# A change to a kernel

A Trainium2 kernel in raw Bass. Each change is traced through the code before it is run; then its result is given, and at the end why.

## The inputs

From the reference program:

~~~python
D_MODEL = 1024
BATCH = 1
SEQ = 512
DEPTH = 2
GRID_W = 64
CTX_LEN = 256
HEAD_DIM = 64
ATTN_W = D_MODEL // 2
N_Q_HEADS = ATTN_W // HEAD_DIM
N_KV_HEADS = max(1, N_Q_HEADS // 4)
GQA_GROUP = N_Q_HEADS // N_KV_HEADS
KV_W = N_KV_HEADS * HEAD_DIM
ROPE_AXIS_DIM = HEAD_DIM // 2
ROPE_THETA = 10000.0
Q_BLOCK = 128
FOURIER_W = D_MODEL // 4
FOURIER_GROUPS = 4
FOURIER_GROUP_DIM = FOURIER_W // FOURIER_GROUPS
HYENA_W = D_MODEL - ATTN_W - FOURIER_W
HYENA_BANDS = 16
HYENA_EMB = 1 + 2 * HYENA_BANDS
HYENA_FILTER_W = 64
HYENA_FAST_DECAY = 0.3
HYENA_SLOW_DECAY = 1.5
HYENA_TARGET = 1e-2
MIX_W = ATTN_W + FOURIER_W + HYENA_W
Q0 = 0
K0 = ATTN_W
V0 = K0 + KV_W
F0 = V0 + KV_W
H0 = F0 + FOURIER_W
IN_W = H0 + 3 * HYENA_W
D_FF = int(math.ceil(8 * D_MODEL / 3 / 128)) * 128
NORM_EPS = 1e-6
DEPTH_2 = 1
N_HEADS_DIL = D_MODEL // (2 * HEAD_DIM)
N_HEADS_NA = D_MODEL // (2 * HEAD_DIM)
WIDTH_DIL = N_HEADS_DIL * HEAD_DIM
WIDTH_NA = N_HEADS_NA * HEAD_DIM
NA_Q_ROWS = 4
def setup_inputs(seed=0):
    out = dict(first_inputs(seed))
    for name, value in second_inputs(seed + 1).items():
        if name != "x":
            out[name + "_2"] = value
    return out
def setup_inputs(seed=0):
    import zlib
    import numpy as np
    out = dict(_drawn_inputs(seed))
    spreads = {}
    factors = {'g_q': 8.0,
     'g_k': 8.0,
     'b_hy_conv': 7.871,
     'hy_b1': 2.955,
     'hy_fr1': 8.0,
     'hy_b2': 3.051,
     'hy_fr2': 8.0,
     'b_ffn_conv': 2.693,
     'g_out_dil_2': 3.976,
     'g_out_na_2': 4.962,
     'norm_ffn_g_2': 3.495,
     'b_group_2': 8.0,
     'b_router_2': 8.0,
     'norm_final_g_2': 2.915}
    for name, (base, spread) in spreads.items():
        noise = np.random.default_rng([zlib.crc32(name.encode()), seed]).standard_normal(out[name].shape)
        drawn = base * np.exp(spread * noise) if base else spread * noise
        out[name] = jnp.asarray(drawn.astype(out[name].dtype))
    for name, factor in factors.items():
        out[name] = (out[name] * factor).astype(out[name].dtype)
    return out
~~~

## The kernel

This version passes the check below. Parts that the changes do not touch are left out, as marked.

~~~python
import math
from contextlib import ExitStack
import numpy as np
import concourse.bass as bass
from concourse import mybir
F32 = mybir.dt.float32
F32R = mybir.dt.float32r
U32 = mybir.dt.uint32
ALU = mybir.AluOpType
ACT = mybir.ActivationFunctionType
AX_X = mybir.AxisListType.X
P = 128
D = 1024
KT = D // P
TX, TC = 512, 256
T = TX + TC
DEPTH = 2
# ... lines 18 to 20 left out
FF = 2816
PAIRS = 11
CHUNKS = FF // P // PAIRS
NGRP, EPG, DEXP = 4, 4, 256
EPS = 1e-6
SCALE = HD ** -0.5
SLAB = KT * P
RING = 3
# ... lines 29 to 36 left out
IN_T, OUT_T = 14, KT
UP_T = 2 * PAIRS
FFN_SLABS = UP_T + PAIRS
FFN_TILES = UP_T + KT
LAYER_SLABS = IN_T + OUT_T + CHUNKS * FFN_SLABS
LAYER_TILES = IN_T + OUT_T + CHUNKS * FFN_TILES
# ... lines 43 to 45 left out
UNIT_SLABS = 6
# ... lines 47 to 51 left out
B2_SLAB = DEPTH * LAYER_SLABS
B2_TILE = DEPTH * LAYER_TILES
# ... lines 54 to 64 left out
    for L in range(DEPTH):
# ... lines 66 to 90 left out
V2 = DEPTH * V_LAYER
V2_MIX, V2_OUT, V2_FFN = V2, V2 + 8, V2 + 16
N_VEC = V2 + 24
MAGIC = 12582912.0
TWO_PI_HI = 6.28125
TWO_PI_LO = 2 * math.pi - TWO_PI_HI
# ... lines 97 to 102 stand in the diff
    for u in range(1, UNITS):
        order += [(u, j) for j in range(4)] + [(u - 1, 4), (u - 1, 5)]
    return order + [(UNITS - 1, 4), (UNITS - 1, 5)]
M_ORDER = moe_order()
M_AT = {key: n for n, key in enumerate(M_ORDER)}
# ... lines 108 to 110 left out
def program(nc, dram, out):
# ... lines 112 to 114 left out
    def place(nbytes):
        o = at[0]
        at[0] += (nbytes + 31) // 32 * 32
        return o
    def sb(name, shape, off, dt=F32):
        return nc.alloc_sbuf_tensor_at(name, shape, dt, offset=off)
    X_O = place(KT * T * 4)
    WRAW_O = place(RING * SLAB * 4)
    WHI_O = place(RING * SLAB * 4)
    WLO_O = place(RING * SLAB * 4)
    HHI_O = place(KT * T * 4)
    HLO_O = place(KT * T * 4)
    BIG = place(KT * T * 4 + 2 * PAIRS * T * 4)
    SCR = place(5 * T * 4)
# ... lines 129 to 134 left out
    hhi = sb("hhi", [P, KT, T], HHI_O, F32R)
    hlo = sb("hlo", [P, KT, T], HLO_O, F32R)
    ident = sb("ident", [P, P], place(P * 4))
    ones = sb("ones", [P, P], place(P * 4))
# ... lines 139 to 141 left out
    vec = sb("vec", [P, N_VEC], place(N_VEC * 4))
    mod = sb("mod", [P, DEPTH, 6 * KT, 2], place(DEPTH * 6 * KT * 2 * 4))
    mv = sb("mv", [P, DEPTH, 4, KT, 2], place(DEPTH * 4 * KT * 2 * 4))
    cs = sb("cs", [P, KT, MOD_COLS], place(KT * MOD_COLS * 4))
    turned = sb("turned", [P, 8], place(32))
    consts = sb("consts", [P, 16], place(64))
    cconv = sb("cconv", [P, UP_T, 4], place(UP_T * 16))
# ... lines 149 to 154 stand in the diff
    tok_i = sb("tok_i", [P, BLOCKS], place(32), U32)
    ss = sb("ss", [P, 2, 8], place(64))
    MROW_O = place(MOD_GROUP * P * 4)
# ... lines 158 to 160 left out
    eps_c, zero_c = consts[:, 0:1], consts[:, 1:2]
    y = sb("y", [P, KT, T], BIG)
# ... lines 163 to 176 stand in the diff
    pxf = sb("pxf", [P, 2, T], BIG + 6 * T * 4)
    pxh = sb("pxh", [P, NHY, T], BIG + 8 * T * 4)
    M0 = BIG + 14 * T * 4
    cosx = sb("cosx", [P, 2, TX], SCR)
    qsq = sb("qsq", [P, T], SCR + 2 * TX * 4)
    qrs = sb("qrs", [P, 2, T], SCR + 2 * TX * 4 + T * 4)
# ... lines 183 to 228 left out
    s2 = sb("s2", [P, 2, TX], WRAW_O + RAW3[2] * SLAB * 4)
    p2 = sb("p2", [P, 6, TX], SCR)
    rkept = sb("rkept", [P, TX], SCR + 10240)
# ... lines 232 to 257 left out
    def block_landed(b):
        return sem("blocks_in"), 16 * (BLOCK_ORDER.index(b) + 1)
    def token(b, c):
        return xs[:, b, c:c + 1] if b else meta0[:, c - D:c - D + 1]
    ps = nc.alloc_psum_tensor("ps", [P, 8, 512], F32)
    rbc = ps[:, 6:8, :].rearrange("p b n -> p (b n)")
    psf = ps[:, :, :].rearrange("p b n -> p (b n)")
    slots_d = nc.dram_tensor("slot_rows", (BLOCKS * P, ROW), F32, kind="Internal").ap()
    names = {}
    def sem(*key):
        if key not in names:
            names[key] = nc.alloc_semaphore("_".join(map(str, key)))
        return names[key]
    norms = [(L, n) for L in range(DEPTH) for n in ("premix", "postmix", "preffn", "postffn")]
    norms += [(2, "premix")]
    def nth(key):
        return norms.index(key)
    def pre_nth(key):
# ... lines 276 to 293 stand in the diff
        return mix_nth(L) + 1
    def seg_nth(L, s):
# ... lines 296 to 300 left out
    def folded(tt):
        t0, n, half = (0, tt // 2, tt % 2) if tt < TX // P else (TX, tt - TX // P, 0)
# ... lines 303 to 309 left out
    ring_used, acc_free, down_ready = sem("ring_used"), sem("acc_free"), sem("down_ready")
# ... lines 311 to 313 left out
    def bank2(t):
        return 2 * (t % 3)
# ... lines 316 to 325 left out
    segs = {T: [(0, TX, 0), (TX, TC, 1)], TX: [(0, TX, 0)]}
# ... lines 327 to 342 left out
    def halves(L):
        hv, before = [], [0]
# ... lines 345 to 390 left out
        k0, c0 = (4 * tt, TX) if tt < 2 else (4 * (tt - 2), 0)
# ... lines 392 to 396 left out
    def _(sp):
# ... lines 398 to 439 left out
        for h in range(2, NH2):
# ... lines 441 to 444 left out
            for a in range(2):
                half, src = table_half(h, a)
# ... lines 447 to 453 left out
        for n, (u, j) in enumerate(M_ORDER):
# ... lines 455 to 465 left out
            if b < NGRP:
                src = dram["w_moe"][b, UNIT_SLABS * e + j, :, :]
            else:
# ... lines 469 to 474 left out
                src = dram["w_moe"][bass.ds(g, 1), UNIT_SLABS * e + j, :, :].rearrange("a p n -> (a p) n")
            sp.dma_start(mraw2[:, n % MR, :], src).then_inc(landed[n % MR], 16)
    @block.gpsimd
    def _(pool):
        pool.memset(ones[:, :], 1.0).then_inc(sem("cs_ready"), 1)
        pool.memset(cs[:, :, 2:MOD_COLS], 0.0).then_inc(sem("cs_ready"), 1)
        add_after = {}
        for L in range(DEPTH):
            W = T if L == 0 else TX
            add_after[L * LAYER_SLABS + IN_T + OUT_T + RING - 1] = (L, "postmix"), W
            add_after[(L + 1) * LAYER_SLABS + RING - 1] = (L, "postffn"), W
        for n in range(N_SLABS):
            slot = n % RING
            pool.wait_ge(hi_split, n + 1)
            pool.tensor_tensor(wlo[:, slot, :], wraw[:, AT_W[n] % RING, :], whi[:, slot, :].bitcast(F32),
# ... lines 490 to 500 stand in the diff
                pool.wait_ge(sem("o_ready"), UNITS0 * (n // LAYER_SLABS) + 1)
                pool.dma_start(hd5[:, :, :, :], dram["hyf512"]).then_inc(sem("hfwd_in"), 16)
# ... lines 503 to 520 left out
        for tt in range(TX // P):
# ... lines 522 to 546 left out
    def _(pe):
        def slab_ready(n):
            pe.wait_ge(lo_split, n + 1)
        def tile(n, t, bank, slot, rhs, width, first=False, behind=None):
            if not first:
                pe.wait_ge(acc_free, t - 2)
            slab_ready(n)
            for k in range(KT):
                hi, lo = rhs(k)
                passes = [(wh(slot, k), hi), (wh(slot, k), lo), (wl(slot, k), hi)]
                for c0, w, b in segs[width]:
                    for q, (a, r) in enumerate(passes):
                        m = pe.matmul(ps[:, bank + b, 0:w], a, r[:, c0:c0 + w],
                                      start=k == 0 and q == 0, stop=k == KT - 1 and q == 2)
                if k == KT - 1:
                    m.then_inc(slab_done, 1)
                if behind is not None:
                    behind(k)
# ... lines 565 to 582 left out
        def first_tiles(n, t, n0, t0, rhs, widths, first, ready, before, between=None, behind=None):
# ... lines 584 to 625 left out
        def sums(src, width, first, last):
            for tt in range(width // P):
# ... lines 628 to 667 stand in the diff
                    c = MOD_COLS * (2 * z + kk)
# ... lines 669 to 680 left out
        def mod_pair(f, bank, before):
            if f % MOD_GROUP == 0:
                pe.wait_ge(sem("mod_taken"), group_nth(before))
            src = []
# ... lines 685 to 693 left out
        mod_turn(0, MOD_BANK[0])
# ... lines 695 to 701 stand in the diff
                first_pair(5)
# ... lines 703 to 708 left out
        def h_rhs(k):
# ... lines 710 to 718 stand in the diff
                n = arg_nth(L, z, r)
# ... lines 720 to 966 left out
            for s in range(OUT_T):
                if s < sum(EARLY_OUT[L]):
                    early_tile_end(bank2(T0 + IN_T + s), (S0 + IN_T + s) % RING, h_rhs, W, sem("hy_out"), 4 * L)
                else:
                    tile(S0 + IN_T + s, T0 + IN_T + s, bank2(T0 + IN_T + s), (S0 + IN_T + s) % RING, h_rhs, W)
                if L == 0 and s in OUT_PAIRS:
                    q = OUT_PAIRS.index(s)
# ... lines 974 to 983 stand in the diff
                            sem("h_ready"), KT * pre_nth((L, "preffn")))
                for s in range(2, UP_T):
# ... lines 986 to 1003 stand in the diff
                    pe.wait_ge(sem("xt_taken"), c - 1)
                for q in range(4):
                    m = pe.transpose(ps[:, XT_BANK[c % 2], q * P:q * P + P],
                                     x[:, 4 * (c % 2) + q, (c // 2) * P:(c // 2) * P + P], ident[:, :])
                m.then_inc(sem("xt_done"), 1)
        pe.wait_ge(acc_free, B2_TILE + IN2_T)
        pe.wait_ge(sem("qk_lo"), 5 * DEPTH + 16)
# ... lines 1011 to 1083 left out
        for tt in (0, 1):
            row_part(tt, 0)
        slab_ready(O0 + 1)
        for tt in (0, 1):
# ... lines 1088 to 1096 left out
        for tt in range(4):
# ... lines 1098 to 1100 left out
        for tt in range(4):
            row_part(tt, 3).then_inc(sem("row_done") if tt < 3 else slab_done, 1)
        slab_ready(O0 + 4)
        for tt in range(4):
# ... lines 1105 to 1126 left out
        for tt in range(TX // P):
# ... lines 1128 to 1150 left out
        for tt in range(4):
# ... lines 1152 to 1181 left out
        def gate_up(u):
# ... lines 1183 to 1187 left out
            for j in range(4):
# ... lines 1189 to 1195 left out
                for kk in range(2):
                    k = 2 * j + kk
                    col = slice(kk * 512, kk * 512 + 512)
# ... lines 1199 to 1230 left out
    def _(act):
        def split(n):
            if n < N_SLABS:
                act.wait_ge(*in_ring(AT_W[n]))
                if n >= RING:
                    act.wait_ge(slab_done, n - 2)
                act.activation(whi[:, n % RING, :], wraw[:, AT_W[n] % RING, :], ACT.Copy).then_inc(hi_split, 1)
        def split_in(i, step, n):
            landing, count = in_ring(AT_W[n])
            act.wait_ge(landing, i * (16 * step // RING) + count)
            act.wait_ge(slab_done, i * FFN_SLABS + (n - 2))
            act.activation(whi[:, n % RING, :], wraw[:, AT_W[n] % RING, :], ACT.Copy).then_inc(hi_split, 1)
# ... lines 1243 to 1285 stand in the diff
                m.then_inc(sem("full_ready"), 1)
                if between is not None:
# ... lines 1288 to 1290 left out
        def rows(group, bank):
            act.wait_ge(sem("mod_used"), 2 * group_nth(group) + 2)
            act.wait_ge(sem("mod_turned"), group_nth(group))
            act.activation(mrow[:, :], ps[:, bank, :], ACT.Copy).then_inc(sem("mod_rows"), 1)
        act.wait_ge(consts_in, 16 * N_CONST)
        for k in range(KT):
            if k >= 2:
                act.wait_ge(sem("ysq_used"), k - 1)
            act.activation(ysq[:, k % 2, :], x[:, k, :], ACT.Square).then_inc(sem("ysq_ready"), 1)
        act.wait_ge(sem("mod_used"), 2)
        act.activation(mrow[:, :], ps[:, MOD_BANK[0], :], ACT.Copy).then_inc(sem("mod_rows"), 1)
# ... lines 1302 to 1311 left out
        def mods(L, a, b):
            return (lambda k, s: mv[:, L, a, k, s:s + 1]), (lambda k, s: mod[:, L, b * KT + k, s:s + 1])
        for L in range(DEPTH):
# ... lines 1315 to 1322 stand in the diff
            act.dma_start(fl5[:, :, :, :], dram["four512"]).then_inc(sem("ftab_in"), 16)
            act.dma_start(wfo[:, :, :], dram["w_four"][L]).then_inc(sem("ftab_in"), 16)
# ... lines 1325 to 1354 left out
            for s in range(IN_T):
# ... lines 1356 to 1368 left out
                src = psf[:, b * 512:b * 512 + w]
# ... lines 1370 to 1377 left out
                else:
                    t = s - 8
                    v = V_HYC + L * V_LAYER + 4 * t
                    act.activation(pxh[:, t, 0:w], src, ACT.Identity, bias=vec[:, v + 3:v + 4],
                                   scale=vec[:, v + 1:v + 2]).then_inc(sem("hyc_mid"), 1)
# ... lines 1383 to 1459 left out
            for i in range(2, max(shares) + 1, 2):
# ... lines 1461 to 1469 left out
                for z in (i, i + 1):
                    if z in shares and shares[z][4] and steps[shares[z][1]][7]:
                        j, _, q0, k0 = steps[shares[z][1]][:4]
# ... lines 1473 to 1519 left out
            for s in range(OUT_T):
                if s == OUT_T - 1:
                    load_sqrt()
                act.wait_ge(slab_done, S0 + IN_T + s + 1)
                b = bank2(T0 + IN_T + s)
                if s >= 2:
                    act.wait_ge(sem("ysq_used"), (KT - 1) * mix_nth(L) + s - 1)
                act.activation(ysq[:, s % 2, 0:W], psf[:, b * 512:b * 512 + W], ACT.Square)\
                   .then_inc(sem("ysq_ready"), 1)
                act.activation(y[:, s, 0:W], psf[:, b * 512:b * 512 + W], ACT.Copy).then_inc(acc_free, 1)
                if s < OUT_T - 1:
                    split(S0 + IN_T + s + RING)
                if L == 0 and s in OUT_PAIRS[1::2]:
                    q = OUT_PAIRS.index(s) // 2
# ... lines 1534 to 1540 stand in the diff
                act.wait_ge(sem("ysq_ready"), i * KT + KT * ffn_nth(L))
                act.activation(consts[:, 15:16], zero_c, ACT.Silu)
                for p in range(PAIRS):
                    for z in range(2):
                        s = 2 * p + z
                        b = bank2(G0 + s)
# ... lines 1547 to 1549 left out
                        if s == 0:
                            act.wait_ge(sem("cconv_ready"), i + (L * CHUNKS + 1))
                        act.activation(up[:, p % 2, z, 0:W], psf[:, b * 512:b * 512 + W], ACT.Identity,
                                       bias=cconv[:, s, 3:4], scale=cconv[:, s, 1:2]).then_inc(sem("up_mid"), 1)
# ... lines 1554 to 1558 left out
                    act.wait_ge(sem("gate_ready"), i * PAIRS + (L * CHUNKS * PAIRS + p + 1))
                    if p:
                        act.wait_ge(sem("act_ready"), i * PAIRS + (L * CHUNKS * PAIRS + p))
                    elif L:
                        act.wait_ge(sem("act_ready"), i * PAIRS + (L * CHUNKS * PAIRS))
                    act.activation(sil[:, 0:W], up[:, p % 2, 0, 0:W], ACT.Silu).then_inc(sem("silu_done"), 1)
                    act.wait_ge(sem("prod_ready"), i * PAIRS + (L * CHUNKS * PAIRS + p + 1))
                    act.activation(ahi[:, p, 0:W], sil[:, 0:W], ACT.Copy).then_inc(sem("ahi_ready"), 1)
                for o in range(KT):
# ... lines 1568 to 1571 left out
                    act.wait_ge(acc_free, i * FFN_TILES + (G0 + UP_T + o + 1))
                    if o >= 2:
# ... lines 1574 to 1583 stand in the diff
                act.dma_start(table(h)[half, :], src).then_inc(sem("tab_in", 0), 16)
        for s in range(IN2_T):
            n, t = B2_SLAB + s, B2_TILE + s
            if s >= 2:
                split(n + RING)
# ... lines 1589 to 1593 left out
            if s % 12 < 8:
                act.wait_ge(acc_free, t + 1)
                act.activation(qkh[:, 8 * (s // 12) + s % 12, :], px2[:, s, :], ACT.Copy,
                               scale=-SCALE if s % 12 < 4 else 1.0)\
# ... lines 1598 to 1642 left out
        for tt in range(TX // P):
# ... lines 1644 to 1708 left out
        y_squares(BLOCKS - 1)
# ... lines 1710 to 1736 stand in the diff
                if k < KT:
                    if k >= 2:
                        dve.wait_ge(sem("full_ready"), KT * pre_nth(key) + k - 1)
                    dve.tensor_tensor(nt[:, k % 2, 0:width], src[:, k, 0:width], rbc[:, 0:width], ALU.mult)\
                       .then_inc(sem("scaled_ready"), 1)
                if k >= 1:
                    if width == T:
                        dve.wait_ge(sem("scaled_ready"), KT * pre_nth(key) + k)
                        dve.tensor_scalar(nfull[:, (k - 1) % 2, TX:T], nt[:, (k - 1) % 2, TX:T], afn(k - 1, 1), bfn(k - 1, 1),
                                          ALU.mult, ALU.add)
                        dve.drain()
                    dve.wait_ge(sem("full_ready"), KT * pre_nth(key) + k)
                    dve.tensor_tensor(hlo[:, k - 1, 0:width], nfull[:, (k - 1) % 2, 0:width],
                                      hhi[:, k - 1, 0:width].bitcast(F32), ALU.subtract)\
# ... lines 1751 to 1775 stand in the diff
                                         ALU.mult, ALU.add)
            dve.drain()
            for c0, w, b in segs[width]:
# ... lines 1779 to 1782 left out
        def mods(L, a, b):
            return (lambda k, s: mv[:, L, a, k, s:s + 1]), (lambda k, s: mod[:, L, b * KT + k, s:s + 1])
        def bias(group, bank, part):
# ... lines 1786 to 1794 left out
        def gains(L, q, k0=0, k1=KT):
            g, mt, plus = ((V_GPM, 1, 1.0), (V_GQM, 2, 0.0), (V_GPF, 4, 1.0), (V_GQF, 5, 0.0))[q]
            g += L * V_LAYER
            for s in range(2):
                m = dve.scalar_tensor_tensor(mv[:, L, q, k0:k1, s], mod[:, L, mt * KT + k0:mt * KT + k1, s], plus,
                                             vec[:, g + k0:g + k1], ALU.add, ALU.mult)
            return m
        def first_mods(k):
            for q in (k // 2, k // 2 + 1):
                bias(q, MOD_BANK[q], mod_columns(MOD_PART[q]))
            gains(0, 0, k, k + 4).then_inc(sem("mv_ready"), 1)
# ... lines 1806 to 1817 stand in the diff
                dve.reciprocal(qrs[:, j % 2, 0:w], qrs[:, j % 2, 0:w])
                dve.drain()
                g = V0 + (V_GK if j == 0 else V_GQ)
                dve.scalar_tensor_tensor(pxq[:, IN_DST[j], 0:w], pxq[:, IN_DST[j], 0:w], vec[:, g:g + 1],
# ... lines 1822 to 1843 left out
            def filter_taps(z, q):
                n, last = tile_nth(L, z) + q, q == hsegs[L][z][2] - 1
                dst, total = (hpm, hpg)[z], hsum[z]
# ... lines 1847 to 1973 left out
            for i in range(2, max(shares) + 1, 2):
# ... lines 1975 to 1986 left out
                for z in (i, i + 1):
                    if z in shares and shares[z][4] and steps[shares[z][1]][7]:
                        j, _, q0, k0 = steps[shares[z][1]][:4]
# ... lines 1990 to 2018 left out
            for s, c0, nt_ in hsegs[L]:
# ... lines 2020 to 2028 left out
                for c in range(2):
                    dve.wait_ge(sem("hy_hi"), 2 * seg_nth(L, s) + c + 1)
                    dve.tensor_tensor(hlo[:, 6 + c, c0:c0 + w], hub[:, c, c0:c0 + w],
# ... lines 2032 to 2045 stand in the diff
                dve.drain()
# ... lines 2047 to 2058 left out
            with dve.Fori(0, CHUNKS) as i:
                dve.wait_ge(acc_free, i * FFN_TILES + G0)
# ... lines 2061 to 2065 left out
                for p in range(PAIRS):
                    for z in range(2):
                        s = 2 * p + z
                        dve.wait_ge(sem("up_mid"), i * UP_T + (2 * B + s + 1))
                        shifts(up[:, p % 2, z, :], bank2(G0 + s), W, cconv[:, s, 0:1], cconv[:, s, 2:3])\
                            .then_inc(acc_free, 1)
# ... lines 2072 to 2078 left out
                       .then_inc(sem("prod_ready"), 1)
                    dve.wait_ge(sem("ahi_ready"), i * PAIRS + (B + p + 1))
# ... lines 2081 to 2086 stand in the diff
                            mod_columns_of_c(i, len(COL_UP) + q)
                    b = bank2(G0 + UP_T + o)
                    if o < KT - 1:
                        dve.wait_ge(down_ready, i * (KT - 1) + (L * CHUNKS * (KT - 1) + o + 1))
                    else:
                        dve.wait_ge(slab_done, i * FFN_SLABS + (F0 + FFN_SLABS))
# ... lines 2093 to 2102 stand in the diff
                dve.wait_ge(sem("full_ready"), KT * pre_nth((2, "premix")) + k + 1)
# ... lines 2104 to 2116 stand in the diff
            dve.wait_ge(slab_done, n + 1)
            dve.tensor_tensor(px2[:, s, :], ps[:, bank2(t), :], rkept[:, :], ALU.mult).then_inc(acc_free, 1)
# ... lines 2119 to 2184 left out
        for tt in range(TX // P):
# ... lines 2186 to 2202 left out
        for tt in range(TX // P):
# ... lines 2204 to 2258 left out
        before = ps[:, 2, 0:16].rearrange("p (t g) -> p t g", g=NGRP)
# ... lines 2260 to 2289 left out
        for tt in range(TX // P):
# ... lines 2291 to 2400 left out
    row, col = (tok // 64).astype(f), (tok % 64).astype(f)
# ... lines 2402 to 2406 left out
    tt = {0: np.linspace(0.0, 1.0, TX, dtype=f), 1: np.linspace(0.0, 1.0, TC, dtype=f)}
# ... lines 2408 to 2417 left out
    for L in (TX, TC):
# ... lines 2419 to 2428 left out
    for s, L in ((0, TX), (1, TC)):
# ... lines 2430 to 2472 left out
    parts, vec = [], np.zeros((P, N_VEC), np.float32)
    for L in range(DEPTH):
# ... lines 2475 to 2522 left out
def kernel(**inputs):
# ... lines 2524 to 2527 left out
    dram = {n: nc.dram_tensor(f"in_{n}", a.shape, F32, kind="ExternalInput").ap() for n, a in arrays.items()}
# ... lines 2529 to 2532 left out
~~~

## The check

Each version is built for the chip and then run in the instruction-level simulator with its race detector on. The run must end, and the outputs must be finite and agree with the reference within bounds. A version can fail by a data race, a semaphore race, a deadlock, NaN or inf, wrong values, a read of memory that it has not written, or a refusal by the build. The simulator fills memory that was never written with NaN and refuses most reads of bytes that still belong to an earlier tile.

## Change 1, to the kernel above

~~~diff
--- before.py
+++ after.py
@@ -97,6 +97,7 @@
 PI_IN = 3.1415925
 TABW = 3 * P + TX
 SUMS = 504
+CROSS = (488, 496)
 XT_BANK = (5, 1)
 def moe_order():
     order = [(0, j) for j in range(4)]
@@ -149,6 +150,9 @@
     stat = sb("stat", [P, 4, 4], place(64))
     rnorm = sb("rnorm", [P, 2, 2], place(16))
     rcol = sb("rcol", [P, T // P], place(T // P * 4))
+    rcol2 = sb("rcol2", [P, T // P], place(T // P * 4))
+    scol = sb("scol", [P, 2, T // P], place(2 * T // P * 4))
+    g2 = sb("g2", [P, KT, 2], place(KT * 2 * 4))
     goh = sb("goh", [P, TX // P, NGRP], place(64))
     slot_i = sb("slot_i", [P, TX // P], place(32), U32)
     gid_i = sb("gid_i", [1, 4], place(32), U32)
@@ -163,14 +167,16 @@
     ACT_O = BIG + KT * T * 4
     ahi = sb("ahi", [P, PAIRS, T], ACT_O, F32R)
     alo = sb("alo", [P, PAIRS, T], ACT_O + PAIRS * T * 4, F32R)
-    nsq = sb("nsq", [P, 2, T], ACT_O)
+    rdiag2 = sb("rdiag2", [P, T // P, P], ACT_O)
+    xy = sb("xy", [P, T], ACT_O + T * 4)
     rdiag = sb("rdiag", [P, T // P, P], ACT_O + 2 * T * 4)
     nt = sb("nt", [P, 2, T], ACT_O + 3 * T * 4)
     nfull = sb("nfull", [P, 2, T], ACT_O + 5 * T * 4)
-    nrow = sb("nrow", [P, 256], ACT_O + 7 * T * 4)
     up = sb("up", [P, 2, 2, T], SCR)
     ysq = sb("ysq", [P, 2, T], SCR)
     yacc = sb("yacc", [P, T], SCR + 2 * T * 4)
+    xacc = sb("xacc", [P, T], SCR + 3 * T * 4)
+    gacc = sb("gacc", [P, T], SCR + 4 * T * 4)
     sil = sb("sil", [P, T], SCR + 4 * T * 4)
     pxq = sb("pxq", [P, NQT + 2, T], BIG)
     PXK, PXV = NQT, NQT + 1
@@ -276,18 +282,10 @@
         return [k for k in norms if k[1][:4] != "post"].index(key)
     def post_nth(key):
         return [k for k in norms if k[1][:4] == "post"].index(key)
-    def pool_adds(key):
-        return KT if key == (DEPTH - 1, "postffn") else 5
-    def added(key, k):
-        n = post_nth(key)
-        return (sem("x_ready"), 5 * n + k + 1) if k < pool_adds(key) else (sem("x_late"), 3 * n + k - 4)
+    def following(key):
+        return norms[norms.index(key) + 1]
     def sum_nth(key):
         return 0 if key == norms[0] else 1 + post_nth(key)
-    def token_parts(width):
-        w = 256 if width == T else P
-        return w, [c * w % width for c in range(4)]
-    def sq_nth(key):
-        return pre_nth(key) - 1
     def mix_nth(L):
         return 1 + (1 + CHUNKS) * L
     def ffn_nth(L):
@@ -490,11 +488,10 @@
                                ALU.subtract).then_inc(lo_split, 1)
             if n in add_after:
                 key, W = add_after[n]
-                for k in range(pool_adds(key)):
+                for k in range(KT):
                     pool.wait_ge(sem("y_gated"), KT * post_nth(key) + k + 1)
                     pool.tensor_tensor(x[:, k, 0:W], x[:, k, 0:W], y[:, k, 0:W], ALU.add).then_inc(sem("x_ready"), 1)
                 if key[1] == "postmix":
-                    pool.wait_ge(sem("x_late"), 3 * post_nth(key) + 3)
                     pool.drain()
                     pool.memset(y[:, :, 0:W], 0.0).then_inc(sem("y_clear"), 1)
             if n in (IN_T + RING - 1, LAYER_SLABS + IN_T + RING - 1):
@@ -628,40 +625,34 @@
                 m = pe.matmul(ps[:, 7, SUMS + tt:SUMS + tt + 1], src[:, tt * P:tt * P + P], ones[:, 0:1],
                               start=first and tt == 0, stop=last and tt == width // P - 1)
             return m
-        def squares(key, width):
-            for k in range(KT):
-                square(key, width, k, 2)
-            turn_squares(key, width)
-        def square(key, width, k, bank):
-            w, parts = token_parts(width)
-            pe.wait_ge(sem("sq_ready"), (KT + 1) * sq_nth(key) + k + 1)
-            for c, t0 in enumerate(parts):
-                m = pe.matmul(ps[32 * c:32 * c + 32, bank, 0:w], ones[:, 0:32], nsq[:, k % 2, t0:t0 + w],
-                              start=k == 0, stop=k == KT - 1)
-            m.then_inc(sem("sq_used"), 1)
-        def turn_squares(key, width):
-            w, _ = token_parts(width)
-            pe.wait_ge(sem("sq_ready"), (KT + 1) * sq_nth(key) + KT + 1)
-            for tt in range(width // P):
-                c, t0 = tt * P // w, tt * P % w
-                m = pe.matmul(ps[:, 7, SUMS + tt:SUMS + tt + 1], nrow[:, t0:t0 + P], ident[:, 32 * c:32 * c + 1],
-                              start=True, stop=True)
-            m.then_inc(sem("sq_used"), 1)
         def summed_squares(key, width, stage):
             pe.wait_ge(sem("ysum_ready"), sum_nth(key) + 1)
             sums(yacc, width, True, False)
             pe.wait_ge(sem("ysq_ready"), KT * stage + KT)
             sums(ysq[:, (KT - 1) % 2, :], width, False, True).then_inc(sem("ysum_used"), 1)
-        def spread(key, width):
-            rd = rdiag[:, :, :].rearrange("p t n -> p (t n)")
+        def cross_sums(key, width):
+            pe.wait_ge(sem("xsum_ready"), post_nth(key) + 1)
+            for c, src in zip(CROSS, (xacc, gacc)):
+                for tt in range(width // P):
+                    m = pe.matmul(ps[:, 7, c + tt:c + tt + 1], src[:, tt * P:tt * P + P], ones[:, 0:1],
+                                  start=True, stop=True)
+            m.then_inc(sem("xsum_used"), 1)
+        def spread(key, width, bank, diag):
+            rd = diag[:, :, :].rearrange("p t n -> p (t n)")
             half = width // 2
             for z in range(2):
                 pe.wait_ge(sem("rdiag_ready"), 2 * nth(key) + z + 1)
                 for c0, w, b in segs[width]:
                     a, e = max(c0, z * half), min(c0 + w, z * half + half)
                     if a < e:
-                        m = pe.matmul(ps[:, 6 + b, a - c0:e - c0], ones[:, :], rd[:, a:e], start=True, stop=True)
+                        m = pe.matmul(ps[:, bank + b, a - c0:e - c0], ones[:, :], rd[:, a:e], start=True, stop=True)
             m.then_inc(sem("r_ready"), 1)
+        def norm_pair(post, width, stage, t):
+            summed_squares(post, width, stage)
+            cross_sums(post, width)
+            spread(post, width, 6, rdiag)
+            pe.wait_ge(acc_free, t)
+            spread(following(post), width, bank2(t - 1), rdiag2)
         def mod_sums(src, q, bank, last, done):
             for z, slab in enumerate(src):
                 for kk in range(2):
@@ -695,7 +686,7 @@
         first_pair(3)
         summed_squares((0, "premix"), T, 0)
         mod_turn(1, MOD_BANK[1])
-        spread((0, "premix"), T)
+        spread((0, "premix"), T, 6, rdiag)
         def late_mods(k):
             if k == 2:
                 first_pair(4)
@@ -710,9 +701,6 @@
             return hhi[:, k, :], hlo[:, k, :]
         for L in range(DEPTH):
             S0, T0 = L * LAYER_SLABS, L * LAYER_TILES
-            if L:
-                squares((L, "premix"), T)
-                spread((L, "premix"), T)
             first_tiles(S0, T0, S0, T0, h_rhs, [in_width(L, 0), in_width(L, 1)], L == 0,
                         sem("h_ready"), KT * pre_nth((L, "premix")), late_mods if L == 0 else None)
             def filter_arg(z, r):
@@ -974,10 +962,7 @@
                     mod_pair(MOD_GROUP * OUT_G + 2 * q, 6 + q // 2, OUT_G)
                 if L == 0 and s in (3, 6):
                     mod_turn(OUT_G + s // 6, 6 + s // 6)
-            summed_squares((L, "postmix"), W, mix_nth(L))
-            spread((L, "postmix"), W)
-            squares((L, "preffn"), W)
-            spread((L, "preffn"), W)
+            norm_pair((L, "postmix"), W, mix_nth(L), T0 + IN_T + OUT_T)
             F0, G0 = S0 + IN_T + OUT_T, T0 + IN_T + OUT_T
             with pe.Fori(0, CHUNKS) as i:
                 first_tiles(i * FFN_SLABS + F0, i * FFN_TILES + G0, F0, G0, h_rhs, [W, W], False,
@@ -986,18 +971,13 @@
                     tile(i * FFN_SLABS + (F0 + s), i * FFN_TILES + (G0 + s), bank2(G0 + s), (F0 + s) % RING, h_rhs, W)
                 down(i * FFN_SLABS + (F0 + UP_T), i * FFN_TILES + (G0 + UP_T), F0 + UP_T, G0 + UP_T,
                      lambda k: (ahi[:, k, :], alo[:, k, :]), W, i * PAIRS + L * CHUNKS * PAIRS)
-            summed_squares((L, "postffn"), W, ffn_nth(L) + CHUNKS - 1)
-            spread((L, "postffn"), W)
-        def late_rms(k):
-            if k == 3:
-                turn_squares((2, "premix"), TX)
-            if k == KT - 1:
-                spread((2, "premix"), TX)
+            norm_pair((L, "postffn"), W, ffn_nth(L) + CHUNKS - 1, T0 + LAYER_TILES)
         first_tiles(B2_SLAB, B2_TILE, B2_SLAB, B2_TILE, h_rhs, [TX, TX], False,
-                    sem("h_ready"), KT * pre_nth((2, "premix")), None, lambda k: square((2, "premix"), TX, k, 3))
+                    sem("h_ready"), KT * pre_nth((2, "premix")))
         for s in range(2, IN2_T):
-            tile(B2_SLAB + s, B2_TILE + s, bank2(B2_TILE + s), (B2_SLAB + s) % RING, h_rhs, TX, False,
-                 late_rms if s == 2 else None)
+            if s == 2:
+                pe.wait_ge(sem("r_kept"), 1)
+            tile(B2_SLAB + s, B2_TILE + s, bank2(B2_TILE + s), (B2_SLAB + s) % RING, h_rhs, TX)
             if s < 10:
                 c = s - 2
                 if c >= 2:
@@ -1243,43 +1223,28 @@
         def rms(key, width):
             act.activation(rcol[:, 0:width // P], ps[:, 7, SUMS:SUMS + width // P], ACT.Sqrt, bias=eps_c, scale=1.0 / D)\
                .then_inc(sem("std_ready"), 1)
-        def norm_stats(key, width, post):
-            for k, b in enumerate((0, 1, 2, 3, 5, 4, 6, 7)):
-                act.wait_ge(*added(post, b))
-                if k >= 2:
-                    act.wait_ge(sem("sq_used"), (KT + 1) * sq_nth(key) + k - 1)
-                act.activation(nsq[:, k % 2, 0:width], x[:, b, 0:width], ACT.Square)\
-                   .then_inc(sem("sq_ready"), 1)
-            act.wait_ge(sem("sq_used"), (KT + 1) * sq_nth(key) + KT)
-            w, _ = token_parts(width)
-            act.activation(nrow[:, 0:w], ps[:, 2, 0:w], ACT.Copy).then_inc(sem("sq_ready"), 1)
-            act.wait_ge(sem("sq_used"), (KT + 1) * sq_nth(key) + KT + 1)
-            rms(key, width)
+        def paired_rms(post, width):
+            key = following(post)
+            act.wait_ge(sem("scol_ready"), post_nth(post) + 1)
+            act.activation(rcol2[:, 0:width // P], scol[:, 0, 0:width // P], ACT.Sqrt, bias=eps_c, scale=1.0 / D)\
+               .then_inc(sem("std_ready"), 1)
         def load_sqrt():
             act.activation(consts[:, 15:16], zero_c, ACT.Sqrt)
         def summed_rms(key, width):
             act.wait_ge(sem("ysum_used"), sum_nth(key) + 1)
             rms(key, width)
-        def unnormed(key, width, ready, before, gain, bank):
+        def unnormed(width, ready, before, gain):
             for k in range(KT):
                 act.wait_ge(ready, before + k + 1)
                 act.activation(hhi[:, k, 0:width], x[:, k, 0:width], ACT.Copy, scale=gain(k)).then_inc(sem("full_ready"), 1)
-                if k >= 2:
-                    act.wait_ge(sem("sq_used"), (KT + 1) * sq_nth(key) + k - 1)
-                act.activation(nsq[:, k % 2, 0:width], x[:, k, 0:width], ACT.Square).then_inc(sem("sq_ready"), 1)
-            act.wait_ge(sem("sq_used"), (KT + 1) * sq_nth(key) + KT)
-            w, _ = token_parts(width)
-            act.activation(nrow[:, 0:w], ps[:, bank, 0:w], ACT.Copy).then_inc(sem("sq_ready"), 1)
-            split(B2_SLAB + RING)
-            act.wait_ge(sem("sq_used"), (KT + 1) * sq_nth(key) + KT + 1)
-            rms(key, width)
-            split(B2_SLAB + RING + 1)
         def norm_apply(key, width, afn, bfn, between=None):
             for k in range(KT):
                 act.wait_ge(sem("scaled_ready"), KT * pre_nth(key) + k + 1)
                 if k >= 2:
                     act.wait_ge(sem("h_ready"), KT * pre_nth(key) + k - 1)
                 act.activation(nfull[:, k % 2, 0:TX], nt[:, k % 2, 0:TX], ACT.Identity, bias=bfn(k, 0), scale=afn(k, 0))
+                if width == T and key != norms[0]:
+                    act.activation(nfull[:, k % 2, TX:T], nt[:, k % 2, TX:T], ACT.Identity, bias=bfn(k, 1), scale=afn(k, 1))
                 for c0, w, b in segs[width]:
                     m = act.activation(hhi[:, k, c0:c0 + w], nt[:, k % 2, c0:c0 + w], ACT.Identity,
                                        bias=bfn(k, b), scale=afn(k, b))
@@ -1315,8 +1280,6 @@
             S0, T0 = L * LAYER_SLABS, L * LAYER_TILES
             if L == 0:
                 act.wait_ge(sem("mv_ready"), 1)
-            else:
-                norm_stats((L, "premix"), T, (L - 1, "postffn"))
             norm_apply((L, "premix"), T, *mods(L, 0, 0), late_rows if L == 0 else None)
             act.wait_ge(sem("h_ready"), KT * pre_nth((L, "premix")) + KT)
             act.dma_start(cosx[:, :, :], dram["rope"]).then_inc(sem("rope_in"), 16)
@@ -1534,7 +1497,7 @@
                     rows(OUT_G + q, 6 + q)
             summed_rms((L, "postmix"), W)
             split(S0 + IN_T + OUT_T - 1 + RING)
-            norm_stats((L, "preffn"), W, (L, "postmix"))
+            paired_rms((L, "postmix"), W)
             norm_apply((L, "preffn"), W, *mods(L, 2, 3))
             F0, G0 = S0 + IN_T + OUT_T, T0 + IN_T + OUT_T
             with act.Fori(0, CHUNKS) as i:
@@ -1574,10 +1537,12 @@
                         act.wait_ge(sem("ysq_used"), i * (KT - 1) + ((KT - 1) * ffn_nth(L) + o - 1))
                     act.activation(ysq[:, o % 2, 0:W], y[:, o, 0:W], ACT.Square).then_inc(sem("ysq_ready"), 1)
             summed_rms((L, "postffn"), W)
-        unnormed((2, "premix"), TX, sem("x_ready"), 5 * post_nth((1, "postffn")),
-                 lambda k: vec[:, V2_MIX + k:V2_MIX + k + 1], 3)
+            paired_rms((L, "postffn"), W)
+        unnormed(TX, sem("x_ready"), KT * post_nth((1, "postffn")), lambda k: vec[:, V2_MIX + k:V2_MIX + k + 1])
         act.wait_ge(sem("r_ready"), nth((2, "premix")) + 1)
-        act.activation(rkept[:, :], rbc[:, 0:TX], ACT.Copy).then_inc(sem("r_kept"), 1)
+        act.activation(rkept[:, :], ps[:, bank2(B2_TILE - 1), 0:TX], ACT.Copy).then_inc(sem("r_kept"), 1)
+        split(B2_SLAB + RING)
+        split(B2_SLAB + RING + 1)
         def load_table(h):
             for a in range(2):
                 half, src = table_half(h, a)
@@ -1710,27 +1675,51 @@
         y_std(BLOCKS - 1, BLOCKS)
     @block.vector
     def _(dve):
-        def inverse_rms(key, width):
+        def inverse_rms(key, width, col, diag):
             dve.wait_ge(sem("std_ready"), nth(key) + 1)
             n = width // P
-            dve.reciprocal(rcol[:, 0:n], rcol[:, 0:n])
+            dve.reciprocal(col[:, 0:n], col[:, 0:n])
             dve.drain()
             for z in range(2):
                 t0, h = z * n // 2, n // 2
-                dve.tensor_tensor(rdiag[:, t0:t0 + h, :], ident[:, :].unsqueeze(1).to_broadcast([P, h, P]),
-                                  rcol[:, t0:t0 + h].unsqueeze(2).to_broadcast([P, h, P]), ALU.mult)\
+                dve.tensor_tensor(diag[:, t0:t0 + h, :], ident[:, :].unsqueeze(1).to_broadcast([P, h, P]),
+                                  col[:, t0:t0 + h].unsqueeze(2).to_broadcast([P, h, P]), ALU.mult)\
                    .then_inc(sem("rdiag_ready"), 1)
-            dve.wait_ge(sem("r_ready"), nth(key) + 1)
         def add_squares(k, before, width):
             dve.wait_ge(sem("ysq_ready"), before + (k + 1))
             if k == 0:
                 m = dve.tensor_copy(yacc[:, 0:width], ysq[:, 0, 0:width])
             else:
                 m = dve.tensor_tensor(yacc[:, 0:width], yacc[:, 0:width], ysq[:, k % 2, 0:width], ALU.add)
-            m.then_inc(sem("ysq_used"), 1)
+            return m
+        def add_cross(k, L, gate, width, tmp):
+            for c0, w, b in segs[width]:
+                a, q = gacc[:, c0:c0 + w], ysq[:, k % 2, c0:c0 + w]
+                if k == 0:
+                    m = dve.tensor_scalar(a, q, g2[:, k, b:b + 1], None, ALU.mult)
+                else:
+                    m = dve.scalar_tensor_tensor(a, q, g2[:, k, b:b + 1], a, ALU.mult, ALU.add)
+            if k < KT - 1:
+                m.then_inc(sem("ysq_used"), 1)
+            dve.tensor_tensor(tmp, y[:, k, 0:width], x[:, k, 0:width], ALU.mult)
+            dve.drain()
+            for c0, w, b in segs[width]:
+                a, q = xacc[:, c0:c0 + w], tmp[:, c0:c0 + w]
+                if k == 0:
+                    m = dve.tensor_scalar(a, q, mv[:, L, gate, k, b:b + 1], None, ALU.mult)
+                else:
+                    m = dve.scalar_tensor_tensor(a, q, mv[:, L, gate, k, b:b + 1], a, ALU.mult, ALU.add)
+            dve.drain()
+            if k == KT - 1:
+                m.then_inc(sem("xsum_ready"), 1)
+        def gate_squares(L, gate):
+            dve.drain()
+            dve.tensor_tensor(g2[:, :, :], mv[:, L, gate, :, :], mv[:, L, gate, :, :], ALU.mult)
             dve.drain()
         def norm_dve(key, src, width, afn, bfn, between=None):
-            inverse_rms(key, width)
+            inverse_rms(key, width, rcol, rdiag)
+            dve.tensor_copy(scol[:, 0, 0:width // P], ps[:, 7, SUMS:SUMS + width // P])
+            dve.wait_ge(sem("r_ready"), nth(key) + 1)
             if between is not None:
                 between(0)
             for k in range(KT + 1):
@@ -1751,25 +1740,49 @@
                        .then_inc(sem("h_ready"), 1)
                 if between is not None and k == 4:
                     between(4)
-        def post_norm(key, L, gate, width, low=None):
-            inverse_rms(key, width)
-            def add(k):
-                dve.tensor_tensor(x[:, k, 0:width], x[:, k, 0:width], y[:, k, 0:width], ALU.add)\
-                   .then_inc(sem("x_late"), 1)
-            for k in range(KT if low is None else KT + 3):
+        def pair_stats(post, width):
+            inverse_rms(post, width, rcol, rdiag)
+            n = width // P
+            r1, total, t = rcol[:, 0:n], scol[:, 0, 0:n], scol[:, 1, 0:n]
+            dve.wait_ge(sem("xsum_used"), post_nth(post) + 1)
+            dve.tensor_tensor(t, ps[:, 7, CROSS[1]:CROSS[1] + n], r1, ALU.mult)
+            dve.drain()
+            dve.scalar_tensor_tensor(t, ps[:, 7, CROSS[0]:CROSS[0] + n], 2.0, t, ALU.mult, ALU.add)
+            dve.drain()
+            dve.tensor_tensor(t, t, r1, ALU.mult)
+            dve.drain()
+            dve.tensor_tensor(total, total, t, ALU.add)
+            dve.drain()
+            dve.tensor_scalar(total, total, 0.0, None, ALU.max).then_inc(sem("scol_ready"), 1)
+            inverse_rms(following(post), width, rcol2, rdiag2)
+            dve.wait_ge(sem("r_ready"), nth(post) + 1)
+        def gated(key, L, gate, width, k):
+            for c0, w, b in segs[width]:
+                m = dve.scalar_tensor_tensor(y[:, k, c0:c0 + w], y[:, k, c0:c0 + w], mv[:, L, gate, k, b:b + 1],
+                                             rbc[:, c0:c0 + w], ALU.mult, ALU.mult)
+            m.then_inc(sem("y_gated"), 1)
+        def norm_pair(post, L, gate, width, t):
+            pair_stats(post, width)
+            pre = following(post)
+            r2 = psf[:, bank2(t - 1) * 512:bank2(t - 1) * 512 + width]
+            before = KT * pre_nth(pre)
+            for k in range(KT + 3):
                 if k < KT:
-                    for c0, w, b in segs[width]:
-                        m = dve.scalar_tensor_tensor(y[:, k, c0:c0 + w], y[:, k, c0:c0 + w], mv[:, L, gate, k, b:b + 1],
-                                                     rbc[:, c0:c0 + w], ALU.mult, ALU.mult)
-                    m.then_inc(sem("y_gated"), 1)
-                if low is not None and k >= 3:
-                    low(k - 3)
-                if pool_adds(key) < KT and k >= 6:
-                    dve.drain()
-                    add(k - 1)
-            if pool_adds(key) < KT:
-                add(KT - 1)
-            dve.drain()
+                    gated(post, L, gate, width, k)
+                if 2 <= k < KT + 2:
+                    q = k - 2
+                    if q == 0:
+                        dve.wait_ge(sem("r_ready"), nth(pre) + 1)
+                    dve.wait_ge(sem("x_ready"), KT * post_nth(post) + q + 1)
+                    if q >= 2:
+                        dve.wait_ge(sem("full_ready"), before + q - 1)
+                    dve.tensor_tensor(nt[:, q % 2, 0:width], x[:, q, 0:width], r2, ALU.mult)\
+                       .then_inc(sem("scaled_ready"), 1)
+                if k >= 3:
+                    q = k - 3
+                    dve.wait_ge(sem("full_ready"), before + q + 1)
+                    dve.tensor_tensor(hlo[:, q, 0:width], nfull[:, q % 2, 0:width], hhi[:, q, 0:width].bitcast(F32),
+                                      ALU.subtract).then_inc(sem("h_ready"), 1)
         def shifts(dst, bank, width, w0, w2):
             for c0, w, b in segs[width]:
                 dve.scalar_tensor_tensor(dst[:, c0 + 1:c0 + w], ps[:, bank + b, 0:w - 1], w0, dst[:, c0 + 1:c0 + w],
@@ -1806,12 +1819,14 @@
             dve.drain()
         dve.wait_ge(consts_in, 16 * N_CONST)
         for k in range(KT - 1):
-            add_squares(k, 0, T)
+            add_squares(k, 0, T).then_inc(sem("ysq_used"), 1)
+            dve.drain()
         dve.drain().then_inc(sem("ysum_ready"), 1)
         for L in range(DEPTH):
             S0, T0 = L * LAYER_SLABS, L * LAYER_TILES
             V0 = L * V_LAYER
-            norm_dve((L, "premix"), x, T, *mods(L, 0, 0), first_mods if L == 0 else None)
+            if L == 0:
+                norm_dve((L, "premix"), x, T, *mods(L, 0, 0), first_mods)
             def head_norm(j):
                 w = in_width(L, j)
                 dve.wait_ge(sem("qstd_ready"), 5 * L + j + 1)
@@ -2032,14 +2047,20 @@
                                       hhi[:, 6 + c, c0:c0 + w].bitcast(F32), ALU.subtract).then_inc(sem("hy_out"), 1)
             if L == 0:
                 gains(L, 1)
-            for s in range(OUT_T - 1):
-                add_squares(s, KT * mix_nth(L), W)
+            gate_squares(L, 1)
+            for s in range(OUT_T):
+                if s < OUT_T - 1:
+                    add_squares(s, KT * mix_nth(L), W)
+                else:
+                    dve.drain().then_inc(sem("ysum_ready"), 1)
+                    dve.wait_ge(sem("ysq_ready"), KT * mix_nth(L) + KT)
+                dve.wait_ge(acc_free, T0 + IN_T + s + 1)
+                add_cross(s, L, 1, W, xy[:, 0:W])
                 if L == 0 and s in (3, 6):
                     bias(OUT_G + s // 6, 6 + s // 6, mod_columns(OUT_G + s // 6))
-            dve.drain().then_inc(sem("ysum_ready"), 1)
-            gains(L, 3 if L else 2)
-            post_norm((L, "postmix"), L, 1, W)
-            norm_dve((L, "preffn"), x, W, *mods(L, 2, 3))
+                if s == OUT_T - 2:
+                    gains(L, 3 if L else 2)
+            norm_pair((L, "postmix"), L, 1, W, T0 + IN_T + OUT_T)
             F0, G0 = S0 + IN_T + OUT_T, T0 + IN_T + OUT_T
             def mod_columns_of_c(i, n):
                 landing, count = in_ring(AT_C[n])
@@ -2081,6 +2102,10 @@
                     dve.tensor_tensor(alo[:, p, 0:W], sil[:, 0:W], ahi[:, p, 0:W].bitcast(F32), ALU.subtract)\
                        .then_inc(sem("act_ready"), 1)
                 dve.wait_ge(sem("y_clear"), L + 1)
+                if L == 0:
+                    gains(L, 3)
+                gate_squares(L, 3)
+                tmp = psf[:, 3072:3072 + W]
                 for o in range(KT):
                     if L == 0:
                         for q in range(len(COL_DOWN) * o // KT, len(COL_DOWN) * (o + 1) // KT):
@@ -2093,10 +2118,13 @@
                     dve.tensor_tensor(y[:, o, 0:W], y[:, o, 0:W], psf[:, b * 512:b * 512 + W], ALU.add)\
                        .then_inc(acc_free, 1)
                     if o:
+                        dve.drain()
                         add_squares(o - 1, i * KT + KT * ffn_nth(L), W)
+                        add_cross(o - 1, L, 3, W, tmp)
             dve.drain().then_inc(sem("ysum_ready"), 1)
+            dve.wait_ge(sem("ysq_ready"), KT * (ffn_nth(L) + CHUNKS))
+            add_cross(KT - 1, L, 3, W, tmp)
             if L == 0:
-                gains(L, 3)
                 for q in range(3):
                     gains(L + 1, q)
             def unnormed_low(k):
@@ -2104,13 +2132,20 @@
                 dve.scalar_tensor_tensor(hlo[:, k, 0:TX], x[:, k, 0:TX], vec[:, V2_MIX + k:V2_MIX + k + 1],
                                          hhi[:, k, 0:TX].bitcast(F32), ALU.mult, ALU.subtract)\
                    .then_inc(sem("h_ready"), 1)
-            post_norm((L, "postffn"), L, 3, W, unnormed_low if L else None)
+            if L == 0:
+                norm_pair((L, "postffn"), L, 3, W, T0 + LAYER_TILES)
+            else:
+                pair_stats((L, "postffn"), W)
+                for k in range(KT + 3):
+                    if k < KT:
+                        gated((L, "postffn"), L, 3, W, k)
+                    if k >= 3:
+                        unnormed_low(k - 3)
         def qk_low(s):
             dve.wait_ge(sem("qk_hi"), 5 * DEPTH + 8 * (s // 12) + s % 12 + 1)
             dve.scalar_tensor_tensor(px2r[:, s, :], px2[:, s, :], -SCALE if s % 12 < 4 else 1.0,
                                      qkh[:, 8 * (s // 12) + s % 12, :].bitcast(F32), ALU.mult, ALU.subtract)\
                .then_inc(sem("qk_lo"), 1)
-        inverse_rms((2, "premix"), TX)
         dve.wait_ge(sem("r_kept"), 1)
         for s in range(IN2_T):
             n, t = B2_SLAB + s, B2_TILE + s
~~~

### Trace

1. The hunks in order.
- CROSS = (488, 496): columns of bank 7, beside SUMS = 504.
- New SBUF: rcol2, scol, g2 (small); rdiag2 at ACT_O; xy at ACT_O+T*4; xacc and gacc at SCR+3T*4 and SCR+4T*4. nsq and nrow go.
- Pool adds all KT tiles of x; the semaphore x_late goes.
- PE: square, turn_squares and late_rms go. cross_sums, spread with a bank argument, and norm_pair come in.
- ACT: norm_stats becomes paired_rms. unnormed is shortened. norm_apply also writes nfull's context half.
- DVE: add_cross, gate_squares, pair_stats, gated and norm_pair come in. norm_dve copies the sums into scol. The FFN loop gets gains(L, 3), and tmp = psf[:, 3072:3072+W].

2. Arithmetic. With r the post norm's inverse rms and g the gate, the new row sum is Sx + 2r·Σ(g·x·y) + r²·Σ(g²y²). pair_stats forms t = gacc sum·r1, then 2·xacc sum + t, then times r1, and adds it to total. The signs and powers agree. total begins as the x² sum copied in norm_dve and is carried through the four pairs; L=1 uses four of its six columns. The drains separate each dependent pair.

3. Is the FFN accumulation restarted per chunk? CHUNKS = 22/11 = 2. In each trip add_cross runs k = 0..6, and k == 0 overwrites gacc and xacc, so trip 1 discards the partial y of trip 0. k = 7 runs after the loop. ysq_used rises 7 per trip, as `i * (KT - 1)` expects. xsum_ready rises only at k = 7, once per pair.

4. Overlays. T*4 = 3072 bytes. xacc lies on up[:,1,1] and gacc on sil. Can ACT write up[:,1,1] in trip 1 while DVE still adds xacc of trip 0? ACT writes p = 1 after waiting for gate_ready of p = 0; DVE reaches that work only after its add_cross(6). sil is written after the same wait. rdiag2 and xy lie in ahi[0] and ahi[1], which ACT rewrites only after prod_ready in the FFN, past the spreads. rkept (SCR+10240..12288) overlaps xacc (9216..12288), but ACT writes rkept after r_ready of (2, premix), behind PE's cross_sums in PE order. These close.

5. r2 in bank2(t-1). PE waits `pe.wait_ge(acc_free, t)`, so the last tile there has been consumed. The next user is tile t+2. It follows first_tiles, which needs all eight h_ready of that norm; DVE's last read of r2 (q = 7) precedes the last h_ready. For (2, premix) the explicit `pe.wait_ge(sem("r_kept"), 1)` holds tile s = 2.

6. Counts. nth grows by one per norm: post and following take successive std_ready, rdiag_ready (2 each) and r_ready values on PE, ACT and DVE alike. x_ready is KT per post norm on Pool, ACT and DVE. Pool's y memset follows all its own adds and a drain; y_gated puts DVE's writes first. y_clear is waited for before the FFN reads x and y.

7. Deadlock? Pool's last add needs hi_split of B2_SLAB+2, which ACT issues within the FFN split-ahead, before unnormed. The split of B2_SLAB+RING now stands behind r_kept, and only tile s = 3 needs that slab. PE's spread for rkept is issued before first_tiles. In norm_pair, DVE's q = 0 waits for x_ready of tile 0, whose y_gated came two trips earlier. No cycle shows.

8. gains(L, 3) now runs in both trips for L = 0, before the down-phase mod columns. Which columns fill mod part 5, and when, is in lines left out; no verdict rests on it.

9. Bank 7, first place: norm_dve. inverse_rms raises rdiag_ready twice and no longer waits for r_ready. Then comes `dve.tensor_copy(scol[:, 0, 0:width // P], ps[:, 7, SUMS:SUMS + width // P])`, and only after it the r_ready wait. PE's spread((0,"premix"), T, 6, rdiag) is released by rdiag_ready. With half = 384, z = 0 writes bank 6 0:384; z = 1 writes bank 6 384:512 and then bank 7 0:256. Does anything hold that bank 7 write until the copy is done? No semaphore is raised by the copy. The columns, 504:510 against 0:256, are disjoint, but the Trainium skill's PSUM page says that two engines in one bank and quadrant at once collide even on disjoint columns, with an error and wrong data. The copy is short, so overlap in time is possible rather than certain here.

10. Second place: pair_stats with W = T (L = 0). DVE raises rdiag_ready for post, then reads bank 7 at 496 and 488 after xsum_used. PE, having issued cross_sums, proceeds to spread(post), whose third matmul writes bank 7 0:256. Again nothing orders DVE's reads before it.

11. Third place: after ysum_used ACT's rms reads bank 7 at 504, while PE may go straight into cross_sums writing 488 and 496. PE waits only for xsum_ready from DVE, which says nothing of ACT's read.

12. Fourth place, the densest. tmp covers psf 3072:3840 for W = 768, that is bank 6 and bank 7 0:256. After the loop: `dve.drain().then_inc(sem("ysum_ready"), 1)`, then a wait on ysq_ready, then add_cross(7), which writes and reads tmp. PE's summed_squares starts sums(yacc) on ysum_ready and writes bank 7 504:510; then ACT reads them. DVE's tmp traffic and PE's six column sums are released by the same point, with no edge between them. Overlap in time is likely.

13. Did the removed code have this? It raised std_ready, then rdiag_ready, then waited for r_ready at once, and turn_squares came after every x add, hence after every rbc read. Bank 7 was handed over strictly in those printed lines. The added accesses break that.

14. Legality. DVE fp32 writes and reads of PSUM are allowed. Each added instruction has at most one PSUM tensor input: tmp with xacc in SBUF, CROSS columns with SBUF r1 or t, and x with r2. cross_sums uses start=True on closed groups, so cleared bits harm nothing.

15. Weighing. Byte-level ordering, counts, overlays and arithmetic close. What remains open is bank 7 shared by PE with DVE and ACT without ordering, met first in the opening norm and most plainly at the end of the L = 0 FFN. If the race check works by bank, a data race is the forecast; if it compares only bytes, the version would probably pass.

Verdict before the run: it fails with a data race (chance of passing: 42 in 100).

### Result

The version failed with a data race.

~~~text
PsumBankConflict: PSUM bank conflict (core 0): PE WRITE(ps) and the earlier DVE READ(ps) both use PSUM bank 7, partitions 0-31, and nothing orders them: the earlier instruction is DVE instruction #11 and engine PE is only synchronized with DVE instructions through #10.
Prior Instruction I-15396 : DVE TensorCopy out=[dt.float32@scol_72_set:[[12, 128], [1, 6]]] in=[dt.float32@ps_set+4088:[[4096, 128], [1, 6]]] 
Current Instruction I-2147 :  PE Matmult out=[dt.float32@ps_set+3584:[[4096, 128], [1, 256]]] in=[dt.float32@rdiag_86_set+512:[[768, 128], [1, 256]], dt.float32@ones_58_set:[[128, 128], [1, 128]]] start_tensor_calc=True stop_tensor_calc=True tile_size=(128, 128) tile_position=(0, 0)  update:S[r_ready]++1
~~~

## Trying a fix

Step 9 found this fault: DVE's `TensorCopy` (#11, into `scol`) reads bank 7, while PE's `Matmult` updating `r_ready` is ordered only through #10, the second `rdiag_ready` increment. Steps 10 to 12 name the same slip in `pair_stats`, `cross_sums` and the last `add_cross`; all are mended.

~~~diff
--- before.py
+++ after.py
@@ -633,4 +633,5 @@
         def cross_sums(key, width):
             pe.wait_ge(sem("xsum_ready"), post_nth(key) + 1)
+            pe.wait_ge(sem("std_ready"), nth(key) + 1)
             for c, src in zip(CROSS, (xacc, gacc)):
                 for tt in range(width // P):
@@ -1676,9 +1677,11 @@
     @block.vector
     def _(dve):
-        def inverse_rms(key, width, col, diag):
+        def inverse_rms(key, width, col, diag, take=None):
             dve.wait_ge(sem("std_ready"), nth(key) + 1)
             n = width // P
             dve.reciprocal(col[:, 0:n], col[:, 0:n])
             dve.drain()
+            if take is not None:
+                take()
             for z in range(2):
                 t0, h = z * n // 2, n // 2
@@ -1718,6 +1721,6 @@
             dve.drain()
         def norm_dve(key, src, width, afn, bfn, between=None):
-            inverse_rms(key, width, rcol, rdiag)
-            dve.tensor_copy(scol[:, 0, 0:width // P], ps[:, 7, SUMS:SUMS + width // P])
+            inverse_rms(key, width, rcol, rdiag,
+                        lambda: dve.tensor_copy(scol[:, 0, 0:width // P], ps[:, 7, SUMS:SUMS + width // P]))
             dve.wait_ge(sem("r_ready"), nth(key) + 1)
             if between is not None:
@@ -1742,12 +1745,13 @@
                     between(4)
         def pair_stats(post, width):
-            inverse_rms(post, width, rcol, rdiag)
             n = width // P
             r1, total, t = rcol[:, 0:n], scol[:, 0, 0:n], scol[:, 1, 0:n]
-            dve.wait_ge(sem("xsum_used"), post_nth(post) + 1)
-            dve.tensor_tensor(t, ps[:, 7, CROSS[1]:CROSS[1] + n], r1, ALU.mult)
-            dve.drain()
-            dve.scalar_tensor_tensor(t, ps[:, 7, CROSS[0]:CROSS[0] + n], 2.0, t, ALU.mult, ALU.add)
-            dve.drain()
+            def take_cross():
+                dve.wait_ge(sem("xsum_used"), post_nth(post) + 1)
+                dve.tensor_tensor(t, ps[:, 7, CROSS[1]:CROSS[1] + n], r1, ALU.mult)
+                dve.drain()
+                dve.scalar_tensor_tensor(t, ps[:, 7, CROSS[0]:CROSS[0] + n], 2.0, t, ALU.mult, ALU.add)
+                dve.drain()
+            inverse_rms(post, width, rcol, rdiag, take_cross)
             dve.tensor_tensor(t, t, r1, ALU.mult)
             dve.drain()
@@ -2122,7 +2126,7 @@
                         add_squares(o - 1, i * KT + KT * ffn_nth(L), W)
                         add_cross(o - 1, L, 3, W, tmp)
-            dve.drain().then_inc(sem("ysum_ready"), 1)
             dve.wait_ge(sem("ysq_ready"), KT * (ffn_nth(L) + CHUNKS))
             add_cross(KT - 1, L, 3, W, tmp)
+            dve.drain().then_inc(sem("ysum_ready"), 1)
             if L == 0:
                 for q in range(3):
~~~

DVE's bank 7 reads now precede `rdiag_ready`, PE's `cross_sums` waits for ACT's `std_ready`, and the last `tmp` work precedes `ysum_ready`. No cycle arises: `xsum_used` needs no diagonal, and `std_ready` needs only `ysum_used`. Counts and space stay the same. The remaining risks were hidden by the first stop: `gains(L, 3)` inside the loop, `xy` overlaying left-out buffers, and accuracy of the derived sum. Chance of passing: 66 in 100.

The patched version passed the check.

The patched version passed, which confirms the handover of bank 7 as a whole; it was not run on a chip. It cures the fault and keeps the change. At L = 1 `tmp` and the spread of the post norm stay in bank 6, so the order of `take_cross` before `rdiag_ready` and that of `tmp` before `ysum_ready` are not needed there. No run tested the mends for steps 10 to 12 alone. The forecast's "DVE's bank 7 reads now precede `rdiag_ready`" holds for the SUMS and CROSS columns; `gated` still reads `rbc` after `r_ready`.

## Why change 1 failed

The rule that decides is bank and quadrant, not bytes: the check's message and the Trainium skill's PSUM page both give it, so disjoint columns of one bank do not help. Before the change no DVE read of bank 7 stood between `rdiag_ready` and the `r_ready` wait that ended `inverse_rms`. A chip is exposed too: the page says that overlapping accesses raise `PSUM_COLLISION` and mostly corrupt the read. Actual overlap here was not run.

The trace in hindsight. Step 9 decided it. The result settles the doubt in step 15: the check works by bank and quadrant, not by bytes. Steps 10, 11 and 12 name further bank 7 pairs that the failing run stopped short of; the patched version orders all of them, so no run shows any of them failing. Step 8 rested on left-out lines and gave no verdict; the patched version keeps `gains(L, 3)` inside the loop and passes.

To carry over. When a change moves a wait out of a helper or adds a PSUM access after a semaphore increment, check which engine that increment already releases and whether it reads or writes any column of the same bank and quadrant.
